# A change to a kernel

A Trainium2 kernel in raw Bass. Each change is traced through the code before it is run; then its result is given, and at the end why.

## The inputs

From the reference program:

~~~python
D_MODEL = 1024
BATCH = 1
SEQ = 256
DEPTH = 2
N_MIXERS = 3
D_PLE = 256
NORM_EPS = 1e-6
Q_BLOCK = 128
NEG_INF = -1e30
MLA_HEADS = 16
MLA_Q_RANK = 384
MLA_KV_RANK = 256
MLA_NOPE = 64
MLA_ROPE = 32
MLA_V = 64
ROPE_THETA = 10000.0
DIL_PATTERNS = ((128, 1), (512, 4), (2048, 16))
DIL_GROUPS = len(DIL_PATTERNS)
DIL_HEADS = 16
DIL_HEAD_DIM = 64
REL_BUCKETS = 32
REL_MAX_DIST = 2048
FOX_HEADS = 16
FOX_HEAD_DIM = 64
D_FF = -(-8 * D_MODEL // (3 * 256)) * 256
GRID_W = 64
CTX_LEN = 256
EPS = 1e-6
NEG_INF_2 = -1e30
DA_HEADS = 4
DA_HEAD_DIM = 64
DA_QK_WIDTH = DA_HEADS * 2 * DA_HEAD_DIM
DA_V_WIDTH = DA_HEADS * 2 * DA_HEAD_DIM
ROPE_AXIS = DA_HEAD_DIM // 2
ROPE_HALF = ROPE_AXIS // 2
SG_CHUNK = 128
SG_GROUPS = 4
SG_WIDTH = 512
SG_GROUP_DIM = SG_WIDTH // SG_GROUPS
NA_HEADS = 8
NA_HEAD_DIM = 64
NA_WIDTH = NA_HEADS * NA_HEAD_DIM
NA_ROWS_MAX = 8
NA_COLS = 16
N_BRANCH = 3
BRANCH_WIDTH = 512
OFF_KA = 0
OFF_VA = OFF_KA + DA_QK_WIDTH
OFF_KC = OFF_VA + DA_V_WIDTH
def setup_inputs(seed=0):
    out = dict(first_inputs(seed))
    for name, value in second_inputs(seed + 1).items():
        if name != "x":
            out[name + "_2"] = value
    return out
def setup_inputs(seed=0):
    import zlib
    import numpy as np
    out = dict(_drawn_inputs(seed))
    spreads = {}
    factors = {'b_ada_2': 4.078,
     'g_norm_mix_2': 8.0,
     'g_norm_ffn_2': 8.0,
     'da_lambda_2': 8.0,
     'da_subln_g_2': 8.0,
     'sg_ln_g_2': 8.0,
     'sg_ln_b_2': 8.0,
     'sg_b_2': 8.0,
     'na_rpb_2': 8.0,
     'moe_b_group_2': 8.0,
     'moe_b_router_2': 8.0,
     'g_final_2': 2.823}
    for name, (base, spread) in spreads.items():
        noise = np.random.default_rng([zlib.crc32(name.encode()), seed]).standard_normal(out[name].shape)
        drawn = base * np.exp(spread * noise) if base else spread * noise
        out[name] = jnp.asarray(drawn.astype(out[name].dtype))
    for name, factor in factors.items():
        out[name] = (out[name] * factor).astype(out[name].dtype)
    return out
~~~

## The kernel

This version passes the check below. Parts that the changes do not touch are left out, as marked.

~~~python
import math
from contextlib import ExitStack
import numpy as np
import concourse.bass as bass
from concourse import mybir
F32 = mybir.dt.float32
F32R = mybir.dt.float32r
I32 = mybir.dt.int32
U32 = mybir.dt.uint32
ALU = mybir.AluOpType
ACT = mybir.ActivationFunctionType
X = mybir.AxisListType.X
P = 128
D = 1024
KD = D // P
SEQ = 256
LT = SEQ // P
CT = 256 // P
DEPTH = 2
EPS = 1e-6
NEG = -1e30
BANK = 512
# ... lines 23 to 35 left out
NE, NGRP, EPG, D_EXP = 32, 4, 8, 512
CAP = 64
MAX_TILES = LT + CT
MAX_OVER = MAX_TILES * P * 2 // CAP
RING = 4
GELU_K = 2 * math.sqrt(2 / math.pi)
E_RING = 12
E_EXTRA = 2
EG = 4
N_EG = NE // EG
KG = 4
# ... lines 47 to 49 left out
C_IDENT, C_FLIP, C_CAUSAL, C_NAMASK, C_UPPER = 0, 128, 256, 512, 576
C_COS, C_SIN, C_INV, C_EIDX, C_OIDX, C_SEL, C_END = 704, 832, 960, 976, 1008, 1024, 1280
# ... lines 52 to 68 left out
    ar = (t // GRID_W).astype(np.float32)[:, None] * inv
# ... lines 70 to 96 left out
    def next(self, sem, by=1):
        self.n[sem.name] = self.n.get(sem.name, 0) + by
        return self.n[sem.name]
    def now(self, sem):
        return self.n.get(sem.name, 0)
class Gemm:
    def __init__(self, w, k_tiles, chunks, tiles, split=False):
        self.w, self.k_tiles, self.chunks, self.tiles, self.split = w, k_tiles, chunks, tiles, split
        self.groups = [(k, min(KG, k_tiles - k)) for k in range(0, k_tiles, KG)]
        self.first, self.first_split, self.ends = [], [], []
def columns(c0, c1, width=BANK):
    return [(c, min(width, c1 - c)) for c in range(c0, c1, width)]
def build_program(nc, I, out):
    ctx = ExitStack()
    with ctx:
# ... lines 112 to 117 left out
        def sem(name):
            return ctx.enter_context(nc.semaphore(name))
        ring, ring_r = sb_twin("weight_ring", RING * KG * BANK)
        spare, highs = sb_twin("weights_high", 2 * KG * BANK)
        H = sb("hidden", MAX_TILES * D)
        XT, XT_r = sb_twin("x_transposed", KD * MAX_TILES * P)
        Y, Y_r = sb_twin("tokens_out", MAX_TILES * D)
        A, A_r = sb_twin("arena", 18432)
        GT, GT_r = sb_twin("gates", 4 * D)
        C = sb("constants", C_END)
        V = sb("vectors", V_END)
        hs = sb("scaled_rows", 2 * D)
        brow = sb("broadcast_row", D)
# ... lines 131 to 138 left out
        vrow = sb("vector_rows", 64)
        sig_row = A[:, 8192:8192 + 2 * BANK]
        pair = [ctx.enter_context(nc.psum_tensor(f"banks{2 * i}", [P, 2 * BANK], F32)) for i in range(4)]
        ps = [pair[i // 2][:, i % 2 * BANK:(i % 2 + 1) * BANK] for i in range(8)]
# ... lines 143 to 153 left out
        ident = C[:, C_IDENT:C_IDENT + P]
# ... lines 155 to 157 left out
        def ada_bank(layer, place):
            a = layer * ADA_W + place * 2 * KD
            return ada_cols[:, a:a + 2 * KD].rearrange("p (c k) -> p c k", c=2)
        def h_tile(t):
            return H[:, t * D:(t + 1) * D]
        def y_tile(t):
            return Y[:, t * D:(t + 1) * D]
        def xT(kt, t, tiles=MAX_TILES):
            a = (kt * tiles + t) * P
            return XT[:, a:a + P]
        def xT4(g, t, tiles, n):
            return XT[:, :KD * tiles * P].rearrange("p (k t c) -> p k t c", k=KD, t=tiles)[:, 4 * g:4 * g + n, t, :]
        def rows(n):
            return hs[:, n % 2 * D:n % 2 * D + D]
        def ar(a, n):
            return A[:, a:a + n]
        def gelu_row(u):
            return hs[:, u % 4 * BANK:(u % 4 + 1) * BANK]
        def slot(c, kn, width, memory=None):
            n = slots[c]
            if n >= E_RING:
                place, a = ((hs, 0), (GT, 0))[n - E_RING]
                return place[:, a:a + kn * width].rearrange("p (k n) -> p k n", k=kn)
            place = (memory or ring, Y, A, spare, XT)[0 if n < RING else (n - RING) // 2 + 1]
            a = n * KG * BANK if n < RING else (14336 if place is A else 0) + n % 2 * KG * BANK
            return place[:, a:a + kn * width].rearrange("p (k n) -> p k n", k=kn)
        def ring_slot(n):
            return ring[:, n * KG * BANK:(n + 1) * KG * BANK].rearrange("p (k n) -> p k n", k=KG)
        def high(s, kn, width):
            b = high_place[s]
            a = b % 2 * KG * BANK
            return (highs if b < 2 else GT_r)[:, a:a + kn * width].rearrange("p (k n) -> p k n", k=kn)
        def over_down(half):
            return spare[:, half * KG * BANK:(half + 1) * KG * BANK].rearrange("p (k n) -> p k n", k=2)
        w_in = [sem(f"weights_arrived_{i}") for i in range(E_RING + E_EXTRA)]
        arena_free = sem("rows_and_arena_free")
        w_used = sem("weights_used")
        ada_in = [sem(f"condition_weights_in_{i}") for i in range(8)]
        high_ready, low_ready = sem("weights_high_ready"), sem("weights_low_ready")
        acc_ready, acc_used = sem("product_ready"), sem("product_used")
        tr_ready, tr_used = sem("transpose_ready"), sem("transpose_used")
        src_ready = sem("rows_ready")
# ... lines 200 to 204 left out
        misc_ask = sem("misc_asked")
        dve_step, act_step, pool_step = sem("vector_step"), sem("scalar_step"), sem("pool_step")
# ... lines 207 to 216 left out
        na_bias_ready = sem("na_bias_masked")
        na_scores, na_max, na_exp = sem("na_scores_ready"), sem("na_max_ready"), sem("na_exp_ready")
# ... lines 219 to 224 stand in the diff
        gu_ready, esig_ready, hd_ready = sem("expert_gate_up"), sem("expert_sigmoid"), sem("expert_hidden")
        hT_ready, hTs_ready = sem("expert_hiddenT"), sem("expert_hiddenT_copied")
        d_ready, y_ready = sem("expert_down"), sem("expert_y_copied")
        route_ready = sem("route_ready")
        zero_out = sem("zero_out")
        zeros_made, x_in = sem("zeros_made"), [sem(f"x_in_{t}") for t in range(LT)]
# ... lines 231 to 238 stand in the diff
        scratch_out = sem("scratch_out")
        gates_in, ada_bias_in = sem("gates_in"), sem("ada_bias_in")
# ... lines 241 to 247 stand in the diff
        g_ukv = Gemm(I["mla_w_ukv"][0], MLA_KVR // P, columns(0, MLA_H * (NOPE + MLA_V)), LT)
        g_mla_o = Gemm(I["mla_w_o"][0], KD, columns(0, D), LT, split=True)
        g_ff_in = [Gemm(I["ffn_w_in"][i], KD, columns(0, 2 * D_FF),
                        LT, split=True) for i in range(DEPTH)]
        g_ff_out = [Gemm(I["ffn_w_out"][i], D_FF // P, columns(0, D), LT, split=True) for i in range(DEPTH)]
        g_ple_g = [Gemm(I["ple_w_gate"][i], KD, columns(0, D), LT, split=True) for i in range(DEPTH)]
# ... lines 254 to 257 left out
        all_tiles = [LT + CT, LT]
# ... lines 259 to 263 left out
        g_branch = [[Gemm(I["w_branch_2"][i, b], BANK // P, columns(n * BANK, (n + 1) * BANK), all_tiles[i],
                          split=True) for n in range(2) for b in range(3)] for i in range(DEPTH)]
        g_out = [Gemm(I["w_out_2"][i], KD, columns(0, D), all_tiles[i], split=True) for i in range(DEPTH)]
# ... lines 267 to 305 left out
        STREAM, inside = [], {}
# ... lines 307 to 338 left out
        chunks, marks, split_ends = 0, Tally(), []
# ... lines 340 to 377 left out
        def acc_place(n):
            return ps[(n - 1) % 4 + (4 if n in in_upper else 0)]
# ... lines 380 to 386 left out
        YT = KAT
        MERGED_SIG = VC
# ... lines 389 to 395 stand in the diff
        router_w = brow[:, 512:512 + 36 * KD]
        TMP = 5504
# ... lines 398 to 413 left out
        def tile_order(g, n):
            if g in g_kv and n == 0 or g is g_qz[0] and n == 2:
# ... lines 416 to 422 stand in the diff
        class Unit:
            def __init__(self, maps, n_keys, scale, values, width, dest, bias=None, kind="", head=0, tile=0):
                self.maps, self.n_keys, self.scale, self.values = maps, n_keys, scale, values
# ... lines 426 to 517 left out
        def counted(engine, value):
            if not isinstance(value, int):
                value = engine.snap(value)
                engine.wait_ge(const_in, 48)
            return value
        block = ctx.enter_context(nc.Block())
        @block.sync
        def _(sp):
            seen = Tally()
            freed = []
            layer_now, expert_chunk = [0], [0]
            def take_slot(c):
                if prev[c] is not None and (slots[c] < RING or prev[c] >= expert_chunk[0]):
                    sp.wait_ge(*freed[prev[c]])
                    return
                if slots[c] in (4, 5, 6, 7):
                    sp.wait_ge(arena_free, layer_now[0] + 1)
# ... lines 535 to 543 stand in the diff
                    c = len(freed)
                    take_slot(c)
                    src = g.w[k0 * P:(k0 + kn) * P, :].rearrange("(k p) n -> p k n", p=P)[:, :, col:col + width]
                    dst = slot(c, kn, width)
                    sp.dma_start(dst, src).then_inc(w_in[slots[c]], 16)
                    s, value = g.ends[n][i]
# ... lines 550 to 554 left out
            def fetch(which):
                for p in which:
# ... lines 557 to 560 left out
                    if name == "mla_o":
                        sp.wait_ge(o_ready, 2 * MLA_H)
                    elif name == "dil_o":
                        sp.wait_ge(dil_out, 4 * N_PAIRS)
                    elif name in ("mid0", "mid1"):
                        sp.wait_ge(acc_ready, ada_number[ada[opening][0]])
                    elif name in ("ff0", "ff1"):
                        sp.wait_ge(acc_ready, (end_of(g_ff_in[i]), ada_number[ada[f"mid{i}"][0]], ada_number[ada[opening][3]],
                                               end_of(g_ff_out[i]))[n])
                    elif name == "dil":
                        sp.wait_ge(acc_ready, (ada_number[ada["ff0"][1]], ada_number[ada["ff0"][3]], end_of(g_ple_g[0]),
# ... lines 572 to 660 left out
        def _(pe):
# ... lines 662 to 668 left out
            def acc_bank():
                n = made.next(acc_ready)
                if n in in_upper:
                    pe.wait_ge(tr_used, made.now(tr_ready))
                    return acc_place(n)
                before = n - 8 if n - 4 in in_upper else n - 4
                if before > 0:
                    pe.wait_ge(acc_used, before)
                return acc_place(n)
            def tr_bank():
                n = made.next(tr_ready) - 1
                if n >= 4:
                    pe.wait_ge(tr_used, n - 3)
                return ps[4 + n % 4]
            def copied():
                pe.wait_ge(tr_used, made.now(tr_ready))
            def group(g, lhs, banks, c, s, k0, kn, width, order):
                pe.wait_ge(high_ready, s + 1)
                wh, wl = high(s, kn, width), slot(c, kn, width, ring_r)
                for t in order:
                    if k0 == 0:
                        banks[t] = acc_bank()
                    for k in range(kn):
                        xh, xl = lhs(k0 + k, t)
# ... lines 693 to 703 left out
            def first_chunk(g, lhs, turned, inside=None):
                width = g.chunks[0][1]
                split = g.first_split[0]
# ... lines 707 to 709 left out
                for t in dict.fromkeys(t for t, _ in turned):
                    for i, (k0, kn) in enumerate(g.groups):
                        pe.wait_ge(high_ready, split + i + 1)
                        pe.wait_ge(tr_used, turned[t, k0 // 4])
                        wh = high(split + i, kn, width)
                        for k in range(kn):
                            xh, xl = lhs(k0 + k, t)
# ... lines 717 to 720 left out
                for i, (k0, kn) in enumerate(g.groups):
# ... lines 722 to 724 left out
                    for t in order:
# ... lines 726 to 728 left out
                        if k0 + kn == g.k_tiles:
                            last.then_inc(acc_ready, 1)
                    if k0 + kn < g.k_tiles:
                        last.then_inc(w_used, 1)
            def gate_ahead(g, lhs, layer, between):
                width = g.chunks[0][1]
                split = g.first_split[0]
                banks = [acc_bank() for _ in range(g.tiles)]
                for i, (k0, kn) in enumerate(g.groups):
                    pe.wait_ge(high_ready, split + i + 1)
                    pe.wait_ge(low_ready, split + i + 1)
                    wh, wl = high(split + i, kn, width), slot(chunk[0] + i, kn, width, ring_r)
                    for t in range(g.tiles):
                        for k in range(kn):
                            xh = lhs(k0 + k, t)[0]
# ... lines 744 to 747 left out
                for i, (k0, kn) in enumerate(g.groups):
                    wh = high(split + i, kn, width)
                    for t in range(g.tiles):
                        for k in range(kn):
                            last = nc.tensor.matmul(banks[t][:, 0:width], lhs(k0 + k, t)[1], wh[:, k, :],
                                                    start=False, stop=k0 + k == g.k_tiles - 1)
                        if k0 + kn == g.k_tiles:
                            last.then_inc(acc_ready, 1)
# ... lines 756 to 761 stand in the diff
                    return
                col, width = g.chunks[n]
                banks = {}
                for i, (k0, kn) in enumerate(g.groups):
                    if g.split:
                        group(g, lhs, banks, chunk[0], g.first_split[n] + i, k0, kn, width, tile_order(g, n))
                        chunk[0] += 1
                        continue
                    c = next_chunk()
                    w = slot(c, kn, width)
                    for t in range(g.tiles):
                        if k0 == 0:
                            banks[t] = acc_bank()
                        for k in range(kn):
                            last = nc.tensor.matmul(banks[t][:, 0:width], lhs(k0 + k, t), w[:, k, :],
                                                    start=k0 + k == 0, stop=k0 + k == g.k_tiles - 1)
                        if k0 + kn == g.k_tiles:
                            last.then_inc(acc_ready, 1)
                    if k0 + kn < g.k_tiles:
                        last.then_inc(w_used, 1)
            def product(g, lhs, after=None, turned=None, inside=None):
                done = []
                def behind(n):
                    if after is not None:
                        after(n, done[n])
                    for p in ada_hosts.get((g, n), []):
                        pe.wait_ge(acc_used, ada_number[p])
                        transposes([ada_row(p)[:, j * P:(j + 1) * P] for j in range(4)])
                for n in range(len(g.chunks)):
                    product_chunk(g, n, lhs, turned if n == 0 else None, inside)
                    done.append(made.now(acc_ready))
                    if n > 0:
                        behind(n - 1)
                behind(len(g.chunks) - 1)
            def ada_piece(p, bank=None):
                bank = acc_bank() if bank is None else bank
                for half in range(2):
                    pe.wait_ge(*ada_turns[p][half])
                    w = ada_weights(p, half)
                    for k in range(KG):
                        kt = half * KG + k
# ... lines 803 to 805 left out
            def transposes(srcs, m=P):
                bank = tr_bank()
                for n, src in enumerate(srcs):
                    last = nc.tensor.transpose(bank[0:m, n * P:(n + 1) * P], src, ident)
                last.then_inc(tr_ready, 1)
            def turn_rows(tiles, k_tiles=KD, src=rows, order=None, between=None):
                turned = {}
# ... lines 813 to 1132 left out
            def close_block(i, g_o):
                opening, mid, ff = ada[("mla_o", "dil_o")[i]], ada[f"mid{i}"], ada[f"ff{i}"]
                turned = turn_rows(LT, src=y_tile)
# ... lines 1136 to 1138 left out
                turned = turn_rows(LT)
# ... lines 1140 to 1150 left out
                turned = turn_rows(LT, src=h_tile)
# ... lines 1152 to 1157 left out
            turned = turn_rows(LT)
# ... lines 1159 to 1161 left out
            for i in range(DEPTH):
# ... lines 1163 to 1168 left out
                turned = turn_rows(MAX_TILES, order=entry_order[i], between=ada["entry"][1] if i == 0 else None)
# ... lines 1170 to 1172 left out
                def mix_and_turn(n, done):
                    for t in range(tiles if n == 3 else 0):
                        pe.wait_ge(src_ready, seen.next(src_ready))
# ... lines 1176 to 1179 left out
                        last.then_inc(tr_ready, 1)
# ... lines 1181 to 1189 left out
                def first_branch():
                    pe.wait_ge(src_ready, seen.next(src_ready))
                    turn_branch()
                gate_ahead(g_gate[i][0], x_late, i, first_branch)
                for n in range(6):
                    b = n % 3
                    if n > 0:
                        product(g_gate[i][n], x_late)
                    if n < 2:
                        turn_branch()
                    pe.wait_ge(tr_used, branch_turned[b])
# ... lines 1201 to 1234 stand in the diff
                    return bank[:, a * NE:b * NE].rearrange("p (t e) -> p t e", e=NE)
                nc.tensor.matmul(bank[:, 0:NE], upper, ar(RT, NE), start=True, stop=True)
                for t in range(tiles):
                    nc.tensor.matmul(ranks(t + 1, tiles + 1), ones[:, :],
                                            ar(RT + t * NE, NE).unsqueeze(1).broadcast_to([P, tiles - t, NE]),
                                            start=t == 0, stop=False)
                nc.tensor.matmul(bank[:, NE:tiles * NE], upper, ar(RT + NE, (tiles - 1) * NE), start=False,
                                 stop=True).then_inc(tr_ready, 1)
                experts(i)
        @block.scalar
        def _(act):
            seen, made = Tally(), Tally()
# ... lines 1247 to 1252 left out
            def answer(dst, src, func, scale=1.0):
                act.wait_ge(act_req, seen.next(act_req))
                nc.scalar.activation(dst, src, func, scale=scale).then_inc(act_rep, 1)
# ... lines 1256 to 1421 left out
            def weigh(t):
                act.wait_ge(gather_in[t], seen.next(gather_in[t], 32))
                y = ar(YG + 2 * t * D, D)
                nc.scalar.activation(y, y, ACT.Copy, scale=route[:, t:t + 1]).then_inc(weighed, 1)
            def square_and_root(t, scratch=sig_row):
                act.wait_ge(h_ready, seen.next(h_ready))
                square(h_tile(t), 8 + t, D, scratch)
                answer(small[:, 36 + t:37 + t], small[:, 20 + t:21 + t], ACT.Sqrt)
            def scale_and_shift(layer, t):
                for g in range(2):
                    n = entry_turned[layer][t, g]
                    act.wait_ge(tr_ready, n)
                    for k in range(4 * g, 4 * g + 4):
                        dst = Y[:, (k * MAX_TILES + t) * P:(k * MAX_TILES + t + 1) * P]
                        last = nc.scalar.activation(dst, ps[4 + (n - 1) % 4][:, k % 4 * P:(k % 4 + 1) * P], ACT.Identity,
                                                    bias=ada_bank(layer, 0)[:, t // LT, k:k + 1],
# ... lines 1438 to 1444 stand in the diff
                        last = nc.scalar.activation(xT(k, t), ps[4 + (n - 1) % 4][:, k % 4 * P:(k % 4 + 1) * P],
                                                    ACT.Identity, bias=ada_bank(layer, 2)[:, t // LT, k:k + 1],
                                                    scale=gain_column(layer, 1, t, k))
                    last.then_inc(route_x, 1)
# ... lines 1449 to 1463 left out
            def expert_rows(layer, g, j):
                b, n = layer * NE, g * EG + j
                act.wait_ge(xt_ready, b + n + 1)
                if g >= 2:
                    act.wait_ge(gu_ready, b + (g - 1) * EG)
                a = E_XG + g % 2 * KD * EG * CAP + j * BANK
                nc.scalar.activation(A[:, a:a + BANK], pair_bank(n), ACT.Copy).then_inc(xg_ready, 1)
# ... lines 1471 to 1496 left out
            for layer in range(DEPTH):
# ... lines 1498 to 1526 left out
                for n in range(6):
                    following = g_gate[layer][n + 1] if n < 5 else g_out[layer]
                    high_parts(g_branch[layer][n], 0)
                    high_parts(following, 0, 0)
                    for t in range(tiles):
                        answer(ar(MERGED_SIG + t * 512, BANK), ar(MERGED_SIG + t * 512, BANK), ACT.Sigmoid)
# ... lines 1533 to 1543 stand in the diff
                    expert_rows(layer, 0, j)
                expert_stage(layer, 0)
                expert_stage(layer, 1)
# ... lines 1547 to 1554 left out
                with act.If(some > 0):
                    for n in range(2):
                        act.wait_ge(ys_out[n], 16 * (layer + 1) * NE // 2)
                    with act.Fori(0, n_over) as j:
                        act.wait_ge(over["gate_up"], j + 1)
                        nc.scalar.activation(A[own(0), E_SUM:E_SUM + 2 * BANK], pair[0][other(0), :],
                                             ACT.Copy).then_inc(over["halves"], 1)
                        act.wait_ge(over["summed"], j + 1)
                        nc.scalar.activation(A[own(0), E_SG:E_SG + BANK], A[own(0), E_SUM:E_SUM + BANK],
                                             ACT.Sigmoid).then_inc(over["sigmoid"], 1)
                        act.wait_ge(over["down"], j + 1)
                        nc.scalar.activation(A[own(0), E_Y:E_Y + D], pair[1][other(0), :],
                                             ACT.Copy).then_inc(over["y_half"], 1)
                        act.wait_ge(over["y_out"], counted(act, 16 * j + 16))
                        act.wait_ge(over["y_out"], 16 * j + 16)
# ... lines 1570 to 1575 left out
        def _(pool):
# ... lines 1577 to 1742 left out
        def _(dve):
# ... lines 1744 to 1746 left out
            def v(ins, signal=dve_step):
                ins.then_inc(signal, 1)
                dve.wait_ge(signal, made.next(signal))
            def started(ins):
                ins.then_inc(dve_step, 1)
                made.next(dve_step)
            def say(signal):
                v(nc.vector.memset(small[:, 255:256], 0.0), signal)
            def product_bank():
                n = seen.next(acc_ready)
                dve.wait_ge(acc_ready, n)
                return acc_place(n)
            def turned_bank():
                n = seen.next(tr_ready)
                dve.wait_ge(tr_ready, n)
                return ps[4 + (n - 1) % 4]
# ... lines 1763 to 1772 left out
            def spread(col, n, width):
                return col.unsqueeze(2).broadcast_to([P, n, width])
# ... lines 1775 to 2291 left out
            def mark(layer, g):
# ... lines 2293 to 2295 left out
                iota = ar(IOTA, EG * CAP)
                for t in range(tiles):
                    slots_ = marks_of(g, t)
                    at = [route[:, ROWS + (k * MAX_TILES + t) * N_EG + g:ROWS + (k * MAX_TILES + t) * N_EG + g + 1]
# ... lines 2300 to 2302 left out
            def experts(layer):
                b = layer * NE
                def sums(e):
                    dve.wait_ge(halves_ready, b + e + 1)
                    part = A[own(e), E_SUM:E_SUM + 2 * BANK]
                    tt(part, pair[0][own(e), :], part, ALU.add).then_inc(summed, 1)
                def hidden(e):
# ... lines 2310 to 2315 left out
                    dve.wait_ge(gated, b + e + 1)
                    tt(hd, A[own(e), E_SUM + BANK:E_SUM + 2 * BANK], hd, ALU.mult).then_inc(hd_ready, 1)
                def y_sum(e):
                    dve.wait_ge(y_half, b + e + 1)
                    part = A[own(e), E_Y:E_Y + D]
                    tt(part, pair[1][own(e), :], part, ALU.add).then_inc(y_ready, 1)
                def hidden_turned(e):
# ... lines 2323 to 2325 left out
                    copy(A[:, E_HT + e % 2 * 256:E_HT + e % 2 * 256 + 256], ps[5][:, 0:256]).then_inc(hTs_ready, 1)
# ... lines 2327 to 2340 left out
                over, n_over = ov[layer], all_tiles[layer] * P * 2 // CAP
                some = dve.value_load(route_i[0:1, 0:1], min_val=0, max_val=n_over)
# ... lines 2343 to 2360 stand in the diff
                        part = A[own(0), E_SUM:E_SUM + 2 * BANK]
                        tt(part, pair[0][own(0), :], part, ALU.add).then_inc(over["summed"], 1)
                        dve.wait_ge(over["summed"], j + 1)
# ... lines 2364 to 2371 stand in the diff
                        dve.wait_ge(over["y_half"], j + 1)
                        part = A[own(0), E_Y:E_Y + D]
                        tt(part, pair[1][own(0), :], part, ALU.add).then_inc(over["y_copied"], 1)
            for layer in range(DEPTH):
                tiles = all_tiles[layer]
# ... lines 2377 to 2524 left out
                for t in range(tiles):
                    for g in range(2):
                        bank = turned_bank()[:, :].rearrange("p (k c) -> p k c", k=4)
                        parts(*x4_parts(A_r[:, XL:XL + 4096], ar(XL, 4096))(g, t, 4)[:2], bank)
                first_low_parts(g_out[layer])
                say(arena_free)
                dve.wait_ge(gates_in, 16 * (layer + 1))
# ... lines 2532 to 2543 stand in the diff
                def release(t):
                    for _ in range(2):
# ... lines 2546 to 2586 stand in the diff
                masked, floor = rt(5), rt(6, NGRP)
                v(ts(floor, hot_g, -NEG, NEG, ALU.mult, ALU.add))
                m4 = masked.rearrange("p t (g e) -> p t g e", g=NGRP)
                v(tt(m4, logits[:, :, NGRP:].rearrange("p t (g e) -> p t g e", g=NGRP),
                     hot_g.unsqueeze(3).broadcast_to([P, tiles, NGRP, EPG]), ALU.mult))
                v(tt(m4, m4, floor.unsqueeze(3).broadcast_to([P, tiles, NGRP, EPG]), ALU.add))
# ... lines 2593 to 2603 left out
                def pick(k, m, values):
                    v(tt(tmp, (first, second)[k], values, ALU.mult))
# ... lines 2606 to 2611 stand in the diff
                count = ar(RT + 128 * 12 + tiles * NE, NE)
                for k in range(2):
                    pick(k, 0, ranks)
                    place, expert_, _ = picked(k)
# ... lines 2616 to 2719 left out
~~~

## The check

Each version is built for the chip and then run in the instruction-level simulator with its race detector on. The run must end, and the outputs must be finite and agree with the reference within bounds. A version can fail by a data race, a semaphore race, a deadlock, NaN or inf, wrong values, a read of memory that it has not written, or a refusal by the build. The simulator fills memory that was never written with NaN and refuses most reads of bytes that still belong to an earlier tile.

## Change 1, to the kernel above

~~~diff
--- before.py
+++ after.py
@@ -219,6 +219,8 @@
         na_turned = [sem("na_turned_0"), sem("na_turned_1")]
         na_copied = [sem("na_copied_0"), sem("na_copied_1")]
         na_out, na_out_used = sem("na_out_ready"), sem("na_out_used")
+        inverse_ready, inverse_turned, inverse_copied = (sem("inverse_" + n) for n in ("ready", "turned", "copied"))
+        rows_split = sem("rows_split")
         spread_ready = sem("expert_slots_marked")
         ys_out = [sem("expert_y_out_0"), sem("expert_y_out_1")]
         xt_ready, xg_ready = sem("expert_xT_ready"), sem("expert_xT_copied")
@@ -231,8 +233,8 @@
         gather_in = [sem(f"gather_in_{t}") for t in range(MAX_TILES)]
         weighed, x_turned = sem("first_expert_weighed"), sem("x_scaled_and_shifted")
         gated, halves_ready, summed, y_half = (sem("expert_" + n) for n in ("gated", "halves", "summed", "y_half"))
-        ov = [{n: sem(f"over{i}_{n}") for n in ("marked", "marked_one", "moved", "w_in", "xT", "xT_copied", "gate_up", "halves", "summed", "sigmoid", "gated", "y_half", "hidden",
-                                               "hiddenT", "hiddenT_copied", "down", "y_copied", "y_out")}
+        ov = [{n: sem(f"over{i}_{n}") for n in ("marked", "vector_step", "w_in", "xT", "xT_copied", "gate_up", "halves", "summed",
+                                               "sigmoid", "y_half", "hidden", "hiddenT", "hiddenT_copied", "down", "y_copied", "y_out")}
               for i in range(DEPTH)]
         final_ready = sem("final_ready")
         result_out = sem("result_out")
@@ -241,7 +243,7 @@
         low_saved, low_back = sem("x_low_saved"), sem("x_low_back")
         port_free = sem("vector_port_free")
         sq_ready, h_ready = sem("squares_ready"), sem("hidden_ready")
-        route_x, logits_ready, logits_copied = sem("route_x_ready"), sem("logits_ready"), sem("logits_copied")
+        route_x, logits_ready = sem("route_x_ready"), sem("logits_ready")
         skew_out, rpb_out = sem("bias_rows_repeated"), sem("rpb_rows_repeated")
         g_mla_a = Gemm(I["mla_w_a"][0], KD, columns(0, MLA_QR + MLA_KVR + ROT), LT)
         g_uq = Gemm(I["mla_w_uq"][0], MLA_QR // P, columns(0, MLA_H * MLA_DK), LT)
@@ -389,7 +391,7 @@
         BRANCH = (YA, U, YC)
         XL = QCT
         SG_W = YC + 1024
-        E_XG, E_MARK, XTOK, RT = 0, 4096, 6144, 10240
+        E_XG, E_MARK, XTOK, RT = 6144, 4096, 0, 10240
         E_SUM, E_SG, E_HD, E_Y, E_HT, IOTA = RT, RT + 1024, RT + 1536, RT + 2048, RT + 3072, RT + 3584
         ROWS, OVER_ROWS = 8, 72
         YG = 0
@@ -416,7 +418,10 @@
                 return (2, 3, 0, 1)
             return range(g.tiles)
         entry_turned, route_turned = [], []
-        logits_T = A[0:36, 0:MAX_TILES * P]
+        def route_steps(layers):
+            return sum(2 * n + 2 for n in all_tiles[:layers])
+        def logits_place(layer):
+            return acc_place(g_out[layer].ends[1][-1][1] - all_tiles[layer] + 1)
         def gain_column(layer, which, t, k):
             c = (which * 2 + t // LT) * 8 + k
             return ccol[:, c:c + 1]
@@ -535,9 +540,9 @@
                 elif slots[c] in (8, 9):
                     sp.wait_ge(*last_high[layer_now[0]][slots[c] - 8])
                 elif slots[c] in (12, 13):
-                    sp.wait_ge(route_x, 2 * sum(all_tiles[:layer_now[0] + 1]))
+                    sp.wait_ge(route_x, route_steps(layer_now[0] + 1) - 2)
                 elif slots[c] >= 10:
-                    sp.wait_ge(logits_ready, sum(all_tiles[:layer_now[0] + 1]))
+                    sp.wait_ge(route_x, route_steps(layer_now[0] + 1))
             def stream(g, n):
                 col, width = g.chunks[n]
                 for i, (k0, kn) in enumerate(g.groups):
@@ -756,6 +761,33 @@
                     if k0 + kn < g.k_tiles:
                         last.then_inc(w_used, 1)
                 chunk[0] += len(g.groups)
+            def last_chunk(g, lhs, inside, behind):
+                n = len(g.chunks) - 1
+                width, split = g.chunks[n][1], g.first_split[n]
+                lows = [slot(chunk[0] + i, kn, width, ring_r) for i, (_, kn) in enumerate(g.groups)]
+                chunk[0] += len(g.groups)
+                for t in range(g.tiles):
+                    bank = acc_bank()
+                    for i, (k0, kn) in enumerate(g.groups):
+                        if t == 0:
+                            pe.wait_ge(high_ready, split + i + 1)
+                        wh = high(split + i, kn, width)
+                        for k in range(kn):
+                            xh, xl = lhs(k0 + k, t)
+                            nc.tensor.matmul(bank[:, 0:width], xh, wh[:, k, :], start=k0 + k == 0, stop=False)
+                            nc.tensor.matmul(bank[:, 0:width], xl, wh[:, k, :], start=False, stop=False)
+                    inside(t)
+                    for i, (k0, kn) in enumerate(g.groups):
+                        if t == 0:
+                            pe.wait_ge(low_ready, split + i + 1)
+                        for k in range(kn):
+                            last = nc.tensor.matmul(bank[:, 0:width], lhs(k0 + k, t)[0], lows[i][:, k, :],
+                                                    start=False, stop=k0 + k == g.k_tiles - 1)
+                        if k0 + kn == g.k_tiles:
+                            last.then_inc(acc_ready, 1)
+                        elif t == g.tiles - 1:
+                            last.then_inc(w_used, 1)
+                    behind(t)
             def product_chunk(g, n, lhs, turned=None, inside=None):
                 if turned is not None:
                     first_chunk(g, lhs, turned, inside)
@@ -1201,34 +1233,43 @@
                     product(g_branch[i][n], lambda kt, t, b=b: [
                         A_r[:, a:a + P] for a in (YT + ((b * 4 + kt) * MAX_TILES + t) * P, BRANCH[b] + (t * 4 + kt) * P)])
                 turned = turn_rows(tiles, src=y_tile)
-                product(g_out[i], x_late, turned=turned)
+                product_chunk(g_out[i], 0, x_late, turned)
                 turned = {}
                 route_turned.append(turned)
-                def turn_back(t):
-                    pe.wait_ge(route_x, seen.next(route_x, 2))
-                    for g in range(2):
-                        transposes([xT(4 * g + j, t) for j in range(4)])
-                    if t == 0:
-                        pe.wait_ge(src_ready, seen.next(src_ready))
-                        pe.wait_ge(acc_used, made.now(acc_ready))
-                    for kt in range(KD):
-                        last = nc.tensor.matmul(ps[t][0:36, 0:P], router_w[:, kt * 36:(kt + 1) * 36], xT(kt, t),
-                                                start=kt == 0, stop=kt == KD - 1)
-                    last.then_inc(logits_ready, 1)
-                for t in range(tiles):
-                    pe.wait_ge(src_ready, seen.next(src_ready))
+                def turn_out(t):
+                    pe.wait_ge(src_ready, seen.next(src_ready, 2 if t == 1 and tiles > LT else 1))
                     for k in range(0, KD, 4):
                         transposes([rows(t)[:, j * P:(j + 1) * P] for j in range(k, k + 4)])
                         turned[t, k // 4] = made.now(tr_ready)
-                    if t > 0:
-                        turn_back(t - 1)
+                def logits(t):
+                    pe.wait_ge(route_x, seen.next(route_x, 2))
+                    dst = logits_place(i)[:, t * 36:(t + 1) * 36]
+                    if t == 0:
+                        pe.wait_ge(acc_used, made.now(acc_ready) - tiles + 1)
+                        if tiles == LT:
+                            pe.wait_ge(src_ready, seen.next(src_ready))
+                    for kt in range(KD):
+                        last = nc.tensor.matmul(dst, xT(kt, t), router_w[:, kt * 36:(kt + 1) * 36],
+                                                start=kt == 0, stop=kt == KD - 1)
+                    last.then_inc(logits_ready, 1)
+                def turn_back(t):
+                    for g in range(2):
+                        transposes([xT(4 * g + j, t) for j in range(4)])
+                        turned["back", t, g] = made.now(tr_ready)
+                def turn_before(t):
+                    if t >= 1:
+                        turn_out(t - 1)
+                def logits_before(t):
+                    if t >= 2:
+                        logits(t - 2)
+                        turn_back(t - 2)
+                last_chunk(g_out[i], x_late, turn_before, logits_before)
+                logits(tiles - 2)
+                turn_out(tiles - 1)
+                turn_back(tiles - 2)
+                logits(tiles - 1)
                 turn_back(tiles - 1)
-                pe.wait_ge(logits_copied, seen.next(logits_copied, tiles))
-                bank = tr_bank()
-                for t in range(tiles):
-                    last = nc.tensor.transpose(bank[:, t * 36:(t + 1) * 36], logits_T[:, t * P:(t + 1) * P],
-                                               ident[0:36, 0:36])
-                last.then_inc(tr_ready, 1)
+                seen.next(route_x, 2)
                 pe.wait_ge(src_ready, seen.next(src_ready))
                 bank = tr_bank()
                 def ranks(a, b):
@@ -1438,7 +1479,7 @@
                                                     scale=gain_column(layer, 0, t, k))
                     last.then_inc(x_turned, 1)
             def scale_and_shift_out(layer, t):
-                for g in range(2):
+                for g in range(2 if t < all_tiles[layer] - 1 else 1):
                     n = route_turned[layer][t, g]
                     act.wait_ge(tr_ready, n)
                     for k in range(4 * g, 4 * g + 4):
@@ -1533,11 +1574,17 @@
                     high_parts(following, 0, 1)
                 high_parts(g_out[layer], 1)
                 root_table()
-                for n in range(tiles + 1):
-                    if n < tiles:
-                        square_and_root(n, ar(1024, D))
+                for n in range(tiles):
                     if n > 0:
                         scale_and_shift_out(layer, n - 1)
+                    square_and_root(n, ar(E_MARK, D))
+                scale_and_shift_out(layer, tiles - 1)
+                for g in range(2):
+                    n = route_turned[layer]["back", tiles - 1, g]
+                    act.wait_ge(tr_ready, n)
+                    dst = ar(XTOK + (tiles - 1) * D, D).rearrange("p (r q) -> p r q", r=KD)[:, :, g * 64:(g + 1) * 64]
+                    src = ps[4 + (n - 1) % 4][:, :].rearrange("p (q r) -> p r q", r=KD)
+                    nc.scalar.activation(dst, src, ACT.Copy).then_inc(route_x, 1)
                 answer(ar(RT + 128, tiles * 4), ar(RT + 128, tiles * 4), ACT.Exp)
                 answer(small[:, 104:104 + tiles], small[:, 104:104 + tiles], ACT.Exp)
                 for j in range(EG):
@@ -2343,18 +2390,19 @@
                 with dve.If(some > 0):
                     dve.wait_ge(y_ready, b + NE)
                     dve.wait_ge(xt_ready, b + NE)
+                    steps_ = all_tiles[layer] + 2
                     with dve.Fori(0, n_over) as j:
                         for t in range(all_tiles[layer]):
                             slots_ = marks_of(0, t)[:, 0:CAP]
                             at = [route[:, OVER_ROWS + k * MAX_TILES + t:OVER_ROWS + k * MAX_TILES + t + 1] for k in range(2)]
-                            ts(slots_, ar(IOTA, CAP), at[0], None, ALU.is_equal).then_inc(over["marked_one"], 1)
-                            dve.wait_ge(over["marked_one"], counted(dve, all_tiles[layer] * j + t + 1))
+                            ts(slots_, ar(IOTA, CAP), at[0], None, ALU.is_equal).then_inc(over["vector_step"], 1)
+                            dve.wait_ge(over["vector_step"], counted(dve, steps_ * j + t + 1))
                             last = stt(slots_, ar(IOTA, CAP), at[1], slots_, ALU.is_equal, ALU.add)
                         last.then_inc(over["marked"], 1)
                         dve.wait_ge(over["marked"], j + 1)
                         part = route[:, OVER_ROWS:OVER_ROWS + 2 * MAX_TILES]
-                        ts(part, part, -float(CAP), None, ALU.add).then_inc(over["moved"], 1)
-                        dve.wait_ge(over["moved"], j + 1)
+                        ts(part, part, -float(CAP), None, ALU.add).then_inc(over["vector_step"], 1)
+                        dve.wait_ge(over["vector_step"], counted(dve, steps_ * j + steps_ - 1))
                         dve.wait_ge(over["xT"], j + 1)
                         copy(A[:, E_XG:E_XG + 512], ps[4][:, :]).then_inc(over["xT_copied"], 1)
                         dve.wait_ge(over["halves"], j + 1)
@@ -2364,8 +2412,8 @@
                         dve.wait_ge(over["sigmoid"], j + 1)
                         hd = A[own(0), E_HD:E_HD + 512]
                         tt(hd, A[own(0), E_SUM:E_SUM + 512], A[own(0), E_SG:E_SG + 512],
-                           ALU.mult).then_inc(over["gated"], 1)
-                        dve.wait_ge(over["gated"], j + 1)
+                           ALU.mult).then_inc(over["vector_step"], 1)
+                        dve.wait_ge(over["vector_step"], counted(dve, steps_ * j + steps_))
                         tt(hd, A[own(0), E_SUM + 512:E_SUM + 1024], hd, ALU.mult).then_inc(over["hidden"], 1)
                         dve.wait_ge(over["hiddenT"], j + 1)
                         copy(A[:, E_HT:E_HT + 256], ps[5][:, 0:256]).then_inc(over["hiddenT_copied"], 1)
@@ -2532,12 +2580,17 @@
                 def gate(which, t, half):
                     a = (which * 2 + t // LT) * D + half * BANK
                     return GT[:, a:a + BANK]
-                for n in range(2):
-                    for t in range(tiles):
-                        bank = product_bank()
-                        v(tt(rows(0)[:, 0:BANK], bank[:, :], gate(0, t, n), ALU.mult), acc_used)
-                        part = h_tile(t)[:, n * BANK:(n + 1) * BANK]
-                        v(tt(part, part, rows(0)[:, 0:BANK], ALU.add), h_ready if n == 1 else dve_step)
+                for t in range(tiles):
+                    bank = product_bank()
+                    v(tt(hs[:, t * BANK:(t + 1) * BANK], bank[:, :], gate(0, t, 0), ALU.mult), acc_used)
+                for t in range(tiles):
+                    part = h_tile(t)[:, 0:BANK]
+                    v(tt(part, part, hs[:, t * BANK:(t + 1) * BANK], ALU.add))
+                def second_half(t):
+                    bank = product_bank()
+                    v(tt(rows(t)[:, 0:BANK], bank[:, :], gate(0, t, 1), ALU.mult), acc_used)
+                    part = h_tile(t)[:, BANK:D]
+                    v(tt(part, part, rows(t)[:, 0:BANK], ALU.add), h_ready)
                 def scale(t):
                     root_of(t, 48 + t)
                     v(ts(rows(t), h_tile(t), small[:, 48 + t:49 + t], None, ALU.mult), src_ready)
@@ -2546,41 +2599,56 @@
                         turned_bank()
                         dve.wait_ge(route_x, seen.next(route_x))
                         say(tr_used)
+                def release_last():
+                    turned_bank()
+                    bank = turned_bank()
+                    t = tiles - 1
+                    for k in range(4, KD):
+                        last = ts(xT(k, t), bank[:, (k - 4) * P:(k - 3) * P], gain_column(layer, 1, t, k),
+                                  ada_bank(layer, 2)[:, t // LT, k:k + 1], ALU.mult, ALU.add)
+                        if k < KD - 1:
+                            started(last)
+                    last.then_inc(route_x, 1)
+                    dve.wait_ge(route_x, seen.next(route_x, 2))
+                    say(tr_used)
+                    say(tr_used)
                 def copy_back(t):
                     for g in range(2):
                         dst = ar(XTOK + t * D, D).rearrange("p (r q) -> p r q", r=KD)[:, :, g * 64:(g + 1) * 64]
                         v(copy(dst, turned_bank()[:, :].rearrange("p (q r) -> p r q", r=KD)), tr_used)
-                    dve.wait_ge(logits_ready, seen.next(logits_ready))
-                    v(copy(logits_T[:, t * P:(t + 1) * P], ps[t][0:36, 0:P]), logits_copied)
                 def rt(n, width=NE):
                     return ar(RT + 128 * n, tiles * width).rearrange("p (t e) -> p t e", t=tiles)
                 n_blocks = tiles * P // CAP
                 iota, limits = rt(2), ar(RT + 128 * 20, n_blocks - 1)
                 e_idx = C[:, C_EIDX:C_EIDX + NE].unsqueeze(1).broadcast_to([P, tiles, NE])
-                for n in range(tiles + 2):
-                    if n < tiles:
-                        scale(n)
-                    if n == 1:
+                group_start = ar(RT + 128 * 14, N_EG)
+                def tables():
+                    v(ts(iota, e_idx, -64.0, None, ALU.add))
+                    slot_of = ar(IOTA, EG * CAP).rearrange("p (a c) -> p a c", a=NE)
+                    per = EG * CAP // NE
+                    v(ts(ar(RT + 128 * 3, NE), C[:, C_EIDX:C_EIDX + NE], float(per), None, ALU.mult))
+                    v(tt(slot_of, spread(ar(RT + 128 * 3, NE), NE, per),
+                         C[:, C_OIDX:C_OIDX + per].unsqueeze(1).broadcast_to([P, NE, per]), ALU.add))
+                    v(ts(group_start, C[:, C_OIDX:C_OIDX + N_EG], float(EG * CAP), None, ALU.mult))
+                    v(ts(limits, C[:, C_OIDX + 1:C_OIDX + n_blocks], float(CAP), None, ALU.mult))
+                    v(nc.vector.memset(ar(RT + 128 * 10, 256), 0.0))
+                for n in range(tiles):
+                    second_half(n)
+                    if n >= 1:
+                        release(n - 1)
+                    scale(n)
+                    if n == 0:
                         loaded(2)
                         say(src_ready)
-                    if 1 <= n <= tiles:
-                        release(n - 1)
+                        tables()
                     if n >= 2:
                         copy_back(n - 2)
-                v(ts(iota, e_idx, -64.0, None, ALU.add))
-                slot_of = ar(IOTA, EG * CAP).rearrange("p (a c) -> p a c", a=NE)
-                per = EG * CAP // NE
-                v(ts(ar(RT + 128 * 3, NE), C[:, C_EIDX:C_EIDX + NE], float(per), None, ALU.mult))
-                v(tt(slot_of, spread(ar(RT + 128 * 3, NE), NE, per),
-                     C[:, C_OIDX:C_OIDX + per].unsqueeze(1).broadcast_to([P, NE, per]), ALU.add))
-                group_start = ar(RT + 128 * 14, N_EG)
-                v(ts(group_start, C[:, C_OIDX:C_OIDX + N_EG], float(EG * CAP), None, ALU.mult))
-                v(ts(limits, C[:, C_OIDX + 1:C_OIDX + n_blocks], float(CAP), None, ALU.mult))
-                v(nc.vector.memset(ar(RT + 128 * 10, 256), 0.0))
+                release_last()
+                copy_back(tiles - 2)
                 logits = ar(RT + 128 * 22, 144)[:, 0:tiles * 36].rearrange("p (t e) -> p t e", t=tiles)
-                bank = turned_bank()
-                v(tt(logits, bank[:, 0:tiles * 36].rearrange("p (t e) -> p t e", t=tiles),
-                     vrow[:, 0:36].unsqueeze(1).broadcast_to([P, tiles, 36]), ALU.add), tr_used)
+                dve.wait_ge(logits_ready, seen.next(logits_ready, tiles))
+                v(tt(logits, logits_place(layer)[:, 0:tiles * 36].rearrange("p (t e) -> p t e", t=tiles),
+                     vrow[:, 0:36].unsqueeze(1).broadcast_to([P, tiles, 36]), ALU.add))
                 g_log = logits[:, :, 0:NGRP]
                 hot_g, tmp_g = rt(3, NGRP), rt(4, NGRP)
                 first_max(hot_g, g_log, iota[:, :, 0:NGRP], tiles, NGRP, tmp_g, 164)
@@ -2606,6 +2674,7 @@
                     v(red(picked(k)[m], tmp, X, ALU.add))
                 for k in range(2):
                     pick(k, 1, e_idx)
+                release(tiles - 1)
                 bank = turned_bank()
                 v(copy(ar(RT + 128 * 12, 160)[:, 0:(tiles + 1) * NE], bank[:, 0:(tiles + 1) * NE]), tr_used)
                 ranks = ar(RT + 128 * 12, tiles * NE).rearrange("p (t e) -> p t e", t=tiles)
~~~

### Trace

1. The hunks, in order.
 - Semaphores: `inverse_ready/turned/copied` and `rows_split` are added. In `ov`, `marked_one`, `moved` and `gated` become one `vector_step`. `logits_copied` goes.
 - Arena: `E_XG` 0→6144, `XTOK` 6144→0. `logits_T` goes; `route_steps` and `logits_place` come.
 - SP: slots 12, 13 wait `route_steps - 2`; slots 10, 11 wait `route_steps`.
 - PE: `last_chunk`, `turn_out`, `logits`, `turn_back` replace the old tail.
 - ACT: half of the last tile's scaling goes, the last copy back comes, and the squares' scratch moves to `E_MARK`.
 - DVE overflow loop: counts on `vector_step`.
 - DVE tail: `second_half`, `release_last`, `tables`, a late `release`.

2. Count `route_x` for tiles=4. ACT `scale_and_shift_out(t)` gives one increment per g: 2 each for t=0..2, 1 for t=3, so 7. `release_last` adds 1, giving 8. ACT's copy back adds 2, giving 10 = 2*4+2. `route_steps(1)` = 10, and `-2` = 8 means all of XT is written. For tiles=2: 2+1+1+2 = 6, so the total is 16.

3. Can different increments meet one `route_x` wait? DVE increments it in `release_last` while ACT increments it too. DVE's release(2) waits 5 and 6, met by ACT alone. ACT's 7th is g=0 of t=3, and the 8th is DVE's. DVE's `last.then_inc` may fire before ACT's 7th, but the next wait is `seen.next(route_x, 2)` = 8, which needs both. PE `logits(3)` waits 8; `logits(2)` waits 6. Can DVE's increment make 6 before ACT's 6th? DVE issues `release_last` after release(2), which waited for 6. ACT's 9th and 10th follow `route_turned["back", 3, g]`, which PE issues after `logits(3)` waited for 8. Each wait is met by fixed increments.

4. PE order at tiles=4 in `last_chunk`:
 - t=0: inside(0) does nothing.
 - t=1: turn_out(0).
 - t=2: turn_out(1), finish, logits(0), turn_back(0).
 - t=3: turn_out(2), finish, logits(1), turn_back(1).
 - After: logits(2), turn_out(3), turn_back(2), logits(3), turn_back(3).
 The `tr_ready` sequence is out0, out1, back0, out2, back1, out3, back2, back3.

5. DVE `turned_bank` order. n=0: nothing released. n=1: release(0), two banks. n=2: release(1), copy_back(0). n=3: release(2), copy_back(1). Then `release_last` takes out3, `copy_back(2)` takes back2, and the late `release(3)` takes back3. This matches the PE order exactly. That late `release` waits `route_x` 9 and 10, ACT's copies. At tiles=2 PE gives out0 in t=1, logits(0), out1, back0, logits(1), back1. DVE gives release(0), release_last, copy_back(0), release(1), which also matches.

6. Could the banks deadlock? `tr_bank` call n waits `tr_used >= n-3`, so four banks are free to run ahead. At tiles=4, out3 is calls n=10, 11 counted from out0 and needs back0 or out2 part used: with n=10, `tr_used` 7, that is the first bank of out2. DVE's release(2) comes at n=3, before scale(3), and needs ACT's scale_and_shift_out(2), which ACT does before square 3. So it progresses. back1 is n=8, 9 and needs 5, 6, back0, copied at DVE n=2. That needs second_half(2), the product of t=2, finished earlier. turn_out(2) in t=3 is n=6, 7 and needs 3, 4, out1, released at n=2. It closes.

7. ACT against DVE. ACT per n: shift_out(n-1), then the square of n, which waits `h_ready` from second_half(n). DVE at n: second_half(n), release(n-1) needs shift_out(n-1), scale(n) needs the root. ACT's shift_out(n-1) needs turn_out(n-1), which PE does inside product n, before product n's stop. DVE second_half(n) needs that product. The chain runs forward.

8. `acc_bank` for the last chunk. Four banks serve it; product n of chunk 1 waits `acc_used` n-4, which is chunk 0's same tile. DVE's first loop frees all four. At tiles=2 the distance is looser.

9. `logits_place(i)`: `ends[1][-1][1]` is the end number of chunk 1, minus tiles plus 1, the first tile's bank. At logits(0) for tiles=4, three products are made, `made.now - 3` = the first product of the chunk, used. The bank is free for writing. At tiles=2 logits(0) runs after `last_chunk`, `made.now - 1` = the first of two. This also closes. Each logits tile writes distinct columns with its own start; no group is open across tiles, so cleared bits lose nothing. The operands: xT(kt,t) is the stationary one with 128 columns, `router_w` the moving one with 36; the output is [128, 36], right for `[:, t*36:...]`. DVE waits `logits_ready` for all tiles before reading, and ACT does not read there.

10. Who reuses that bank afterwards without a wait? The experts write `pair[0]` and so on. DVE's logits read precedes the routing rows, and PE waits `src_ready` for those before `ranks`. That orders it.

11. `src_ready` count. DVE says: scale(0), then the loaded one, then scale(1), (2), (3), then routing. At tiles=4: turn_out(0) waits 1, turn_out(1) waits 3, that is scale(1), with the router weights included; logits(0) follows. At tiles=2: turn_out(0) waits 1; logits(0) waits 2; turn_out(1) waits 3. All from DVE in order.

12. `rows(t)` has two halves. second_half(t) writes `rows(t)[:, 0:512]` while PE may still transpose rows(t-2). For t=2: out0 is turned before product 1 stops, and second_half(2) follows release(0), which waited out0. second_half(3) precedes release(2) but follows release(1). It closes. The first loop's four hs quarters: the prior readers are y_tile transposes and branch work, and the quarters are read by DVE before reuse. ACT's `gelu_row` use of hs is earlier.

13. ACT's scratch `ar(E_MARK, D)` is 4096..5119. Slots 6, 7 of A start at 14336, so they do not meet it. `XL` = QCT holds 4096 columns, the low parts of y, read by PE as xl in `last_chunk`. Is the new `XTOK` 0..4095 or `E_MARK` in XL while PE still reads it? PE's last product reads XL for tile 3 until that product's high half is done. copy_back(0) writes `XTOK + 0` at DVE n=2, and back0 comes after product 2; DVE's write occurs while PE may be in product 3, reading xl for tile 3. QCT's value is left out. The old scratch `ar(1024, D)` was written after all of n=1's products with `h_ready`; the move to `E_MARK` and the swap of `XTOK` look made to avoid XL, and old 6144 would be hit by overlap. Tables write RT=10240 and IOTA=13824 at n=0, while products 1..3 still run. The passing code's wide use of RT came after all products. The `XTOK` swap away from 6144 suggests XL sits above 5120, and XL's 4096 columns would have to end by 10240; 6144..10239 fits exactly. The printed lines do not contradict it.14. Overflow and expert reuse. `steps_` = 6 for tiles=4: marks give 6j+1..4, the moved step 6j+5 (`steps_ - 1`), the gated step 6j+6 (`steps_`). At tiles=2: 4j+1, 2, 3, 4. The increments come from DVE only, and each is waited for. `E_XG` spans 2*8*4*64 = 4096 columns, 6144..10239, clear of `XTOK` 0..4095, `E_MARK` and RT.

15. The last tile's XTOK is written by ACT, and PE only does `seen.next(route_x, 2)`, with no wait. Does PE read XTOK too early? DVE's `release(tiles - 1)` waits `route_x` 10 before the ranks are copied, and so before any marks. The experts need those marks. The handoff stands through DVE.

16. XT during `last_chunk`. ACT writes xT(·, t) only after turn_out(t), which stands behind product t's stop on PE. The Trainium skill states that matmuls start and complete in program order. The following product reads another tile's columns. SP refills XT (slots 10, 11) at 10, after both last transposes of XT, and hs (slot 12) at 8, after the last rows are turned.

17. `release_last` splits banks: ACT reads out3's g=0 bank, DVE its g=1 bank, so no bank is shared. Its SBUF scalars are [P,1] columns and its PSUM input is a single tensor. `started` tallies `dve_step`, so later waits stay exact. ACT reads back3 while DVE reads back2 or the logits' bank, all different.

18. Weighing. Counts, bank order, start flags and the slot thresholds agree for both layers. The riskiest new access is the early writing of A (XTOK, `E_MARK`, tables) while PE still reads XL. The consistent swap to 6144..10239 speaks for it, though QCT is left out. The last-tile handoff closes at `dve.wait_ge(route_x, seen.next(route_x))` in `release(tiles - 1)`. The forecast is a pass; a data race in the arena is the main residual risk.

Verdict before the run: it passes the check (chance of passing: 75 in 100).

### Result

The version passed the check.

## Why change 1 passed

A near version failed with a data race:

~~~text
RaceCondition: Single-core race (core 0)
READ(broadcast_row) without proper synchronization with prior op WRITE(broadcast_row) that updates misc_in_0 to 96, but this READ only waited on misc_in_0 >= 80. The prior op is SDMA packets on SWDGE queue 0 (qPoolDynamic) engines 0,1,2,3,4,5,6,7,8,9,10,11,12,13,14,15 (#160 on engine 0).
Prior Instruction I-17978 :  PL DMACopy wait:S[misc_asked]>=24 out=[dt.float32@broadcast_row_set+512:[[1024, 128], [36, 8], [1, 36]]] in=[dt.float32@in_router_w_set+36864:[[36, 128], [4608, 8], [1, 36]]] queue=qPoolDynamic mode=Copy oob_is_err=True cce_op=AluOpType.bypass single_packet=False ant_dge_precooked=False  update:S[misc_in_0]+=16
[cut]
~~~

From that version to this one:

~~~diff
--- before.py
+++ after.py
@@ -1238,5 +1238,5 @@
                 route_turned.append(turned)
                 def turn_out(t):
-                    pe.wait_ge(src_ready, seen.next(src_ready, 2 if t == 1 else 1))
+                    pe.wait_ge(src_ready, seen.next(src_ready, 2 if t == 1 and tiles > LT else 1))
                     for k in range(0, KD, 4):
                         transposes([rows(t)[:, j * P:(j + 1) * P] for j in range(k, k + 4)])
@@ -1247,4 +1247,6 @@
                     if t == 0:
                         pe.wait_ge(acc_used, made.now(acc_ready) - tiles + 1)
+                        if tiles == LT:
+                            pe.wait_ge(src_ready, seen.next(src_ready))
                     for kt in range(KD):
                         last = nc.tensor.matmul(dst, xT(kt, t), router_w[:, kt * 36:(kt + 1) * 36],
~~~

The easiest place to break was PE's first read of `router_w`, a view of `broadcast_row`, in `logits(0)`. DVE raises `src_ready` after `scale(0)`, then by `loaded(2)` and `say(src_ready)`, then after `scale(1)`.

With four tiles, `turn_out(1)` takes two counts, reaching 3, before `logits(0)`. With two tiles the order is `turn_out(0)`, `logits(0)`, `turn_out(1)`. The added `if tiles == LT:` wait takes count 2 before the matmul, and `turn_out(1)` then takes only count 3.

The near version took both counts in `turn_out(1)` for either tile count. With two tiles, `logits(0)` had therefore seen only count 1, that of `scale(0)`. The message fits: its prior write is `in_router_w_set+36864`, and 36864 = 1024*36, so it is the second layer's load, where `all_tiles` gives `LT`, two tiles. That load brings `misc_in_0` to 96, and the reader was covered only to 80. The reading instruction is cut off; it is likely the first `logits(0)` matmul.

The rule comes from the code and the message: here the consumer's wait must cover the DMA's completion, directly or through a relayed count. The Trainium skill's DMA page agrees that data has landed only at the full increment. The body of `loaded` is left out.

On a chip. No chip run of this version is shown, and a pass in the simulator leaves that open.

The trace in hindsight. The forecast was right. Step 11 decided it: it counts `src_ready` as 1, 2, 3 for two tiles, with `logits(0)` at 2, exactly where the near version raced.

Step 13 is false where it says the old scratch was written "after all of n=1's products": the old loop raised `h_ready` per tile, so the first square waited only for tile 0's.

Step 13 also rested on the left-out value of `QCT` and inferred from the address swap that `XL` is clear; the pass settles for the simulator that no such overlap race occurred. Step 9 is false for four tiles: at `logits(0)` three banks of the last chunk have been taken, so `made.now(acc_ready) - tiles + 1` is the last product of chunk 0, not the first of the last chunk. The logits bank is safe there through the `route_x` wait: `scale_and_shift_out(0)` follows `turn_out(0)`, which follows `scale(0)` and so `second_half(0)`, the reader of that bank.

Step 12 is false where it names `y_tile` transposes as readers of `hs`: `y_tile` is a view of `Y`. Steps 10 and 12 also lean on left-out expert and `gelu_row` code. The `route_x` totals of 10 and 6 recount correctly.

To carry over. When work is interleaved per tile, list the consumer's order for each tile count the kernel uses, and check that the first read of a DMA-loaded buffer comes after the count that relays its arrival in every case.
